# A change to a kernel

A Trainium2 kernel in Tile for eight cores. Each change is traced through the code before it is run; then its result is given, and at the end why.

## The inputs

From the reference program:

~~~python
D_MODEL = 1024
BATCH = 1
SEQ = 256
DEPTH = 2
CTX_LEN = 256
GRID_W = 64
EPS = 1e-6
N_HEADS = 8
HEAD_DIM = 64
V_DIM = 2 * HEAD_DIM
Q_WIDTH = N_HEADS * 2 * HEAD_DIM
K_WIDTH = N_HEADS * 2 * HEAD_DIM
V_WIDTH = N_HEADS * V_DIM
ATTN_WIDTH = V_WIDTH
Q_BLOCK = 128
ROPE_THETA = 10000.0
AXIS_DIM = HEAD_DIM // 2
ROPE_PAIRS = AXIS_DIM // 2
POOL_WINDOWS = (2, 4, 8, 16)
POOL_GROUPS = len(POOL_WINDOWS)
POOL_WIDTH = 512
POOL_GROUP_DIM = POOL_WIDTH // POOL_GROUPS
N_BRANCHES = 2
OFF_POOL = 0
OFF_Q = OFF_POOL + POOL_WIDTH
OFF_K = OFF_Q + Q_WIDTH
OFF_V = OFF_K + K_WIDTH
OFF_G = OFF_V + V_WIDTH
IN_WIDTH = OFF_G + N_BRANCHES * D_MODEL
D_FF = 2752
N_EXPERTS = 8
TOP_K = 2
D_FF_EXPERT = 1408
N_DENSE = (DEPTH + 1) // 2
N_MOE = DEPTH // 2
kernel_name = "hybrid_pool_diffattn_moe_dit"
_drawn_inputs = setup_float32
def setup_float32(seed: int = 0) -> dict:
    key = jax.random.key(0)
    ks = iter(jax.random.split(key, 32))
    def nrm(shape, scale):
        return jax.random.normal(next(ks), shape, jnp.float32) * scale
    D = D_MODEL
    return {
        "x": nrm((BATCH, SEQ, D), 1.0),
        "c": nrm((BATCH, D), 1.0),
        "ctx": nrm((BATCH, CTX_LEN, D), 1.0),
        "c_ctx": nrm((D,), 1.0),
        "w_mod": nrm((DEPTH, D, 6 * D), 0.5 * D ** -0.5),
        "b_mod": nrm((DEPTH, 6 * D), 0.02),
        "norm1_g": 1.0 + nrm((DEPTH, D), 0.02),
        "norm2_g": 1.0 + nrm((DEPTH, D), 0.02),
        "w_in": nrm((DEPTH, D, IN_WIDTH), D ** -0.5),
        "pool_w": nrm((DEPTH, POOL_GROUPS, POOL_GROUP_DIM, POOL_GROUP_DIM), POOL_GROUP_DIM ** -0.5),
        "pool_scale": 1.0 + nrm((DEPTH, POOL_WIDTH), 0.1),
        "lam_q1": nrm((DEPTH, HEAD_DIM), 0.1),
        "lam_k1": nrm((DEPTH, HEAD_DIM), 0.1),
        "lam_q2": nrm((DEPTH, HEAD_DIM), 0.1),
        "lam_k2": nrm((DEPTH, HEAD_DIM), 0.1),
        "subln_g": 1.0 + nrm((DEPTH, V_DIM), 0.02),
        "w_pool_proj": nrm((DEPTH, POOL_WIDTH, D), POOL_WIDTH ** -0.5),
        "w_attn_proj": nrm((DEPTH, ATTN_WIDTH, D), ATTN_WIDTH ** -0.5),
        "w_out": nrm((DEPTH, D, D), D ** -0.5),
        "ffn_w1": nrm((N_DENSE, D, D_FF), D ** -0.5),
        "ffn_w3": nrm((N_DENSE, D, D_FF), D ** -0.5),
        "ffn_w2": nrm((N_DENSE, D_FF, D), D_FF ** -0.5),
        "router_w": nrm((N_MOE, D, N_EXPERTS), D ** -0.5),
        "moe_w1": nrm((N_MOE, N_EXPERTS, D, D_FF_EXPERT), D ** -0.5),
        "moe_w3": nrm((N_MOE, N_EXPERTS, D, D_FF_EXPERT), D ** -0.5),
        "moe_w2": nrm((N_MOE, N_EXPERTS, D_FF_EXPERT, D), D_FF_EXPERT ** -0.5),
        "final_g": 1.0 + nrm((D,), 0.02),
    }
def setup_float32(seed=0):
    import zlib
    import numpy as np
    out = dict(_drawn_inputs(seed))
    spreads = {}
    factors = {'norm1_g': 5.57,
     'norm2_g': 3.097,
     'lam_q1': 5.113,
     'lam_k1': 5.009,
     'lam_q2': 5.644,
     'lam_k2': 5.085,
     'subln_g': 7.727,
     'final_g': 2.796}
    for name, (base, spread) in spreads.items():
        noise = np.random.default_rng([zlib.crc32(name.encode()), seed]).standard_normal(out[name].shape)
        drawn = base * np.exp(spread * noise) if base else spread * noise
        out[name] = __import__('jax').numpy.asarray(drawn.astype(out[name].dtype))
    for name, factor in factors.items():
        out[name] = (out[name] * factor).astype(out[name].dtype)
    return out
def setup_inputs():
    return {k: jnp.asarray(v).astype(jnp.bfloat16) for k, v in setup_float32(0).items()}
~~~

## The kernel

This version passes the check below. Parts that the changes do not touch are left out, as marked.

~~~python
import math
import ml_dtypes
import numpy as np
import concourse.bass as bass
import concourse.tile as tile
from concourse import mybir
AF = mybir.ActivationFunctionType
ALU = mybir.AluOpType
AX = mybir.AxisListType
BF = mybir.dt.bfloat16
F32 = mybir.dt.float32
HF = mybir.dt.float16
FR = mybir.dt.float32r
EPS = 1e-6
ALL = ("core_a", "core_b", "hbm")
GROUPS = [list(range(8))]
def input_shard_spec():
    col3 = (None, None, ALL)
    return {
        "w_mod": (None, ALL, None),
        "c": (None, ALL),
        "c_ctx": (ALL,),
# ... lines 23 to 32 left out
def _tables():
# ... lines 34 to 46 left out
    for p in range(128):
        ax, half, pair = (p // 32) % 2, (p // 16) % 2, p % 16
        ang = pos[ax] * inv[pair]
        c[p] = np.cos(ang)
        s[p] = np.sin(ang) * (1.0 if half == 0 else -1.0)
    t["ropec"], t["ropes"] = c, s
    oh = np.zeros((8, 128, 8), np.float32)
# ... lines 54 to 56 left out
    bp = np.zeros((4, 256, 256), np.float32)
    for g, w in enumerate((2, 4, 8, 16)):
        for q in range(256):
            lo, hi = max(0, q - w // 2), min(256, q + w // 2)
            bp[g, lo:hi, q] = 1.0 / (hi - lo)
            bp[g, q, q] -= 1.0
# ... lines 63 to 66 left out
class _Plan:
    XLAT = 2.6
    def __init__(self, issue):
        self.eng = {"pe": 0.0, "dve": 0.0, "act": 0.0, "pool": 0.0}
        self.cur, self.cure = 0.0, ""
        self.tasks, self.ev = [], {}
        self.banks, self.xs = [], []
        self.groups, self.chunks, self.done_ev = [], [], None
        self.dma_free, self.hold, self.last, self.lastt = 0.0, 0.0, None, 0.0
        self.issue = issue
    def op(self, e, c, inst):
        st = max(self.eng[e], self.cur + (0.12 if self.cure != e else 0.0))
        self.eng[e] = st + c
        self.cur, self.cure = st + c, e
        self.last, self.lastt = inst, max(self.lastt, st)
        while self.feed():
            pass
    def exchange(self, us):
        self.hold = max(self.hold, self.cur + 1.0)
        self.dma_free = max(self.dma_free, self.cur + 0.8) + us
        self.cur, self.cure = max(self.cur + 1.1 + us, self.dma_free + 0.6), ""
    def quiet(self, us):
        self.hold = max(self.hold, self.cur + us)
    def fork(self, t):
        self.save = (self.cur, self.cure)
        self.cur, self.cure = t, "pe"
    def join(self):
        r = self.cur
        self.cur, self.cure = self.save
        return r
    def add(self, gen, prio, name=None, after=()):
        self.tasks.append({"g": gen, "p": prio, "t": self.cur, "n": name, "w": tuple(after) or None, "e": ""})
    def free(self, *ps):
        self.banks += [(self.cur, p) for p in ps]
    def freex(self, x):
        self.xs.append((self.cur, x))
    def ready(self, k):
        w = k["w"]
        if w is None:
            return k["t"]
        if isinstance(w, int):
            return max(k["t"], self.banks[w - 1][0]) if len(self.banks) >= w else None
        if w == "x4":
            return max(k["t"], self.xs[0][0]) if self.xs else None
        w = (w,) if isinstance(w, str) else w
        if any(n not in self.ev for n in w):
            return None
        return max([k["t"]] + [self.ev[n] for n in w])
    def feed(self, force=False):
        if not self.chunks:
            for i, (name, conds, fn) in enumerate(self.groups):
                if all(c in self.ev for c in conds):
                    self.groups.pop(i)
                    self.chunks, self.done_ev = list(fn()), name
                    break
        if not self.chunks:
            return False
        if not force and self.lastt < max(self.dma_free - 0.9, self.hold):
            return False
        us = 0.0
        for dst, s in self.chunks.pop(0):
            self.issue(dst, s, self.last)
            n = 2.0
            for v in s.shape:
                n *= v
            us += n / 330e3 * (2 if s.shape[-1] < 256 else 1)
        self.dma_free = max(self.dma_free, self.lastt + 0.1) + us
        if not self.chunks:
            self.ev[self.done_ev] = self.dma_free + 1.8
        return True
    def fill(self, until):
        n = min(7, int(0.5 * (until - self.eng["pe"]) / 0.27))
        for _ in range(n if n >= 2 else 0):
            self.cur, self.cure = self.eng["pe"], "pe"
            self.warm()
    def run(self):
        while self.tasks:
            best = None
            for k in self.tasks:
                r = self.ready(k)
                if r is None:
                    continue
                key = max(r, self.eng["pe"] - 0.4) + 0.4 * k["p"]
                if best is None or key < best[0]:
                    best = (key, r, k)
            if best is None:
                if not self.feed(True):
                    raise RuntimeError("plan stuck: " + str([(k["n"], k["w"]) for k in self.tasks]))
                continue
            _, r, k = best
            self.fill(r)
            w, val = k["w"], None
            if isinstance(w, int):
                val = [self.banks.pop(0)[1] for _ in range(w)]
            elif w == "x4":
# ... lines 162 to 166 left out
            except StopIteration:
                self.tasks.remove(k)
                if k["n"]:
                    self.ev[k["n"]] = self.cur
class _Eng:
    def __init__(self, plan, eng, name):
        self._p, self._e, self._n = plan, eng, name
    def __getattr__(self, nm):
        f = getattr(self._e, nm)
        def g(*a, **k):
            r = f(*a, **k)
            size = 1
            for key in ("out", "in_", "in0", "rhs"):
                if key in k:
# ... lines 181 to 183 left out
                    size = max(size, n)
            if self._n == "pe":
                ap = k["rhs"]
                n = 1
# ... lines 188 to 196 left out
            elif self._n == "act":
                c = 0.06 + size * 0.00085 + (0.09 if "accum_out" in k else 0)
            else:
                half = nm in ("tensor_scalar", "tensor_copy") and all(k[q].dtype in (BF, HF) for q in ("out", "in0", "in_") if q in k)
                c = 0.06 + size * (0.0005 if half else 0.00105)
            self._p.op(self._n, c, r)
            return r
        return g
def kernel(tc, ins, outs):
# ... lines 206 to 209 left out
    with ExitStack() as st:
        W = st.enter_context(tc.sbuf_pool(name="wts", bufs=1))
        A = st.enter_context(tc.sbuf_pool(name="act", bufs=2))
        PS = st.enter_context(tc.psum_pool(name="ps", bufs=1))
        def load(dst, src, after=None, eng=None):
            d = (eng or nc.sync).dma_start(out=dst, in_=src)
            if after is not None:
                tc.add_manual_dep(d.ins, after.ins.name, mybir.DependencyInfo(mybir.DependencyClass.Sync, mybir.DependencyReason.DATA), reason="load order")
            return d
        P = _Plan(load)
        TE, DV, AC, GP = (_Eng(P, e, n) for e, n in ((nc.tensor, "pe"), (nc.vector, "dve"), (nc.scalar, "act"), (nc.gpsimd, "pool")))
        P.banks = [(0.0, PS.tile([128, 512], F32, name=f"bank{i}")) for i in range(7)]
        wbank = PS.tile([128, 512], F32, name="wbank")
        P.xs = [(0.0, W.tile([128, 8, 256], HF, name=f"xbuf{i}")) for i in range(6)]
        big = [W.tile([128, 8, 256], HF, name=f"big{i}") for i in range(2)]
        cnt = [0]
        def uid(b):
            cnt[0] += 1
            return f"{b}{cnt[0]}"
        def ps1():
            return P.banks.pop(0)[1]
        wtile = lambda shape, dt, name: W.tile(shape, dt, name=uid(name))
        identf = W.tile([128, 128], F32, name="identf")
        load(identf[:], tabs["identf"][:, :])
        rowa = W.tile([2, 128], BF, name="rowa")
        load(rowa[0:1, :], ins["c_ctx"].rearrange("(o p) -> o p", o=1), eng=nc.scalar)
        load(rowa[1:2, :], ins["c"][:, :], eng=nc.scalar)
        wmod = [W.tile([128, 6144], BF, name="wmod0", tag="wmod"), None]
        load(wmod[0][:, 0:2048], ins["w_mod"][0][:, 0:2048])
        early = W.tile([128, 11, 1024], BF, name="early", tag="m2")
        for s, nm in enumerate(("ctx", "x")):
            load(early[:, 2 * s : 2 * s + 2, :], ins[nm][0].rearrange("(t p) d -> p t d", p=128))
        rows = W.tile([34, 128], BF, name="rows")
        load(rows[0:16, :], ins["norm1_g"].rearrange("l (k p) -> (l k) p", p=128), eng=nc.gpsimd)
        load(rows[16:32, :], ins["norm2_g"].rearrange("l (k p) -> (l k) p", p=128), eng=nc.gpsimd)
        load(rows[32:34, :], ins["subln_g"][:, :], eng=nc.gpsimd)
        rowb = W.tile([96, 128], BF, name="rowb")
        load(rowb[:], ins["b_mod"].rearrange("l (k p) -> (l k) p", p=128), eng=nc.gpsimd)
        pid = nc.sync.partition_id()
        pid2 = nc.sync.snap(pid // 2)
        COLS = {"q": (0, 512, 128), "k": (128, 1536, 128), "v": (256, 2560, 128), "u": (384, 0, 64), "gp": (448, 3584, 128), "ga": (576, 4608, 128)}
        win = [W.tile([128, 8, 704], BF, name=f"win{l}", tag=f"win{l}") for l in range(2)]
        def win_chunks(l, nms, split=2):
            o_ = []
            for nm in nms:
                o, c, w = COLS[nm]
                n = 8 // split
                for i in range(split):
                    o_.append([(win[l][:, i * n : i * n + n, o : o + w], ins["w_in"][l][i * n * 128 : (i + 1) * n * 128, bass.ds(pid * w + c, w)].rearrange("(k p) c -> p k c", p=128))])
            return o_
        ident = W.tile([128, 128], BF, name="ident")
        identh = W.tile([128, 128], HF, name="identh")
        identr = W.tile([128, 128], FR, name="identr")
        perm = W.tile([128, 128], BF, name="perm")
        permr = W.tile([128, 128], FR, name="permr")
        ropec = W.tile([128, 256], F32, name="ropec")
        ropes = W.tile([128, 256], F32, name="ropes")
        bpool = W.tile([128, 2, 256], BF, name="bpool")
        onehot = W.tile([128, 8], F32, name="onehot")
        xown_t = W.tile([128, 4, 128], BF, name="xown_t")
        lamr = W.tile([1, 4, 2, 64], BF, name="lamr")
        for ch in win_chunks(0, "k", 2):
            load(*ch[0])
        onesf = W.tile([128, 128], F32, name="onesf")
        DV.memset(onesf[:], 1.0)
        wsrc = W.tile([128, 512], BF, name="wsrc")
        DV.memset(wsrc[:], 0.0)
        mhalf = W.tile([128, 4], F32, name="mhalf")
        DV.memset(mhalf[:], -0.5)
        warm = W.tile([1, 1], F32, name="warm")
        AC.activation(out=warm[:], in_=mhalf[0:1, 0:1], func=AF.Exp)
        P.warm = lambda: TE.matmul(wbank[:], lhsT=wsrc[:, 0:128], rhs=wsrc[:], start=True, stop=True)
        P.cur, P.cure, P.dma_free = 3.4, "", 7.6
        P.fill(3.4)
        DV.tensor_copy(out=ident[:], in_=identf[:])
        DV.tensor_copy(out=identh[:], in_=identf[:])
        for nm_, t_ in (("xC", 6.4), ("xL", 8.0), ("wm", 5.0), ("k0", 9.6)):
            P.ev["S" + nm_] = t_
        col = lambda nm, l: ins[nm][l].rearrange("(k p) c -> p k c", p=128)
        wap, wout, wpp, poolw, psc = [0, 0], [0, 0], [0, 0], [0, 0], [0, 0]
        def proj_loads(l, part):
            if part == 0:
                poolw[l] = W.tile([128, 4, 128], BF, name=f"poolw{l}", tag="poolw")
                wpp[l] = W.tile([128, 4, 128], BF, name=f"wpp{l}", tag="wpp")
                psc[l] = W.tile([4, 128], BF, name=f"psc{l}")
                return [
                    [(poolw[l][:], ins["pool_w"][l].rearrange("g c d -> c g d")), (psc[l][:], ins["pool_scale"][l].rearrange("(g p) -> g p", p=128))],
                    [(wpp[l][:], col("w_pool_proj", l))],
                ]
            lst, nm = ((wap, "w_attn_proj"), (wout, "w_out"))[part - 1]
            t = W.tile([128, 8, 128], BF, name=f"{nm}{l}", tag=nm)
            lst[l] = t
            return [[(t[:, i * 4 : i * 4 + 4], col(nm, l)[:, i * 4 : i * 4 + 4])] for i in range(2)]
        w13 = W.tile([128, 2, 8, 344], BF, name="w13", tag="w13")
        w2 = W.tile([128, 3, 1024], BF, name="w2")
        blk = W.tile([128, 128], F32, name="blk")
        rw = W.tile([128, 8], BF, name="rw")
        fg = W.tile([128, 256], BF, name="fg")
        def misc0():
            o_ = [[(xown_t[:, 2 * s : 2 * s + 2, :], ins[nm][0][:, bass.ds(pid * 128, 128)].rearrange("(t p) c -> p t c", p=128)) for s, nm in enumerate(("ctx", "x"))]]
            o_[0] += [(lamr[:, i], ins[nm][:, :].unsqueeze(0)) for i, nm in enumerate(("lam_q1", "lam_k1", "lam_q2", "lam_k2"))]
            return o_
        def ffn_loads():
            o_ = []
            for i, nm in enumerate(("ffn_w1", "ffn_w3")):
                src = ins[nm][0].rearrange("(k p) c -> p k c", p=128)
                o_ += [[(w13[:, i, 2 * h : 2 * h + 2], src[:, 2 * h : 2 * h + 2])] for h in range(4)]
            o_ += [[(w2[:, k, :], ins["ffn_w2"][0, k * 128 : k * 128 + 128, :])] for k in range(2)]
            o_.append([(w2[0:88, 2, :], ins["ffn_w2"][0, 256:344, :])])
            return o_
        def wmod_loads(l, c0, c1):
            if l == 1:
                wmod[1] = W.tile([128, 6144], BF, name="wmod1", tag="wmod")
            return [[(wmod[l][:, c : c + 1024], ins["w_mod"][l][:, c : c + 1024])] for c in range(c0, c1, 1024)]
        def misc1():
            return [[(rw[:], ins["router_w"][0][bass.ds(pid * 128, 128), :]), (blk[:], tabs["blk"][:, :])]
                    + [(fg[k4 * 32 : k4 * 32 + 32], ins["final_g"].rearrange("(k c) -> k c", k=4)[k4 : k4 + 1, :].to_broadcast([32, 256])) for k4 in range(4)]]
        MW = (768, 640)
        m1, m3, m2 = [0, 0], [0, 0], [0]
        def moe_up(which, h):
            lst, nm, tags = ((m1, "moe_w1", ("wmod", "win1")), (m3, "moe_w3", ("win0", "w13")))[which]
            t = W.tile([128, 8, MW[h]], BF, name=uid("mw"), tag=tags[h])
            lst[h] = t
            src = ins[nm][0, 0].rearrange("(k p) c -> p k c", p=128)[:, :, h * 768 : h * 768 + MW[h]]
            return [[(t[:, kk : kk + 1, :], src[:, kk : kk + 1, :])] for kk in range(8)]
        def moe_down():
            t = W.tile([128, 11, 1024], BF, name="m2", tag="m2")
            m2[0] = t
            src = ins["moe_w2"][0, 0].rearrange("(k p) c -> p k c", p=128)
            return [[(t[:, a : a + 1, :], src[:, a : a + 1, :])] for a in range(0, 11)]
        def early_loads():
            o_ = win_chunks(0, "q", 2)
            o_.append([(perm[:], tabs["perm"][:, :]), (ropec[:], tabs["ropec"][:, :]), (ropes[:], tabs["ropes"][:, :])])
            o_ += win_chunks(0, "vu", 2)
            o_.append([(onehot[:], tabs["onehot"][bass.ds(pid, 1)].rearrange("o p c -> (o p) c")), (bpool[:], tabs["bpool"][bass.ds(pid2, 1)].rearrange("o (t p) c -> p (o t) c", p=128))])
            return o_
        P.groups = [
            ("Learly", (), early_loads),
            ("Lg0", (), lambda: win_chunks(0, ("gp", "ga"))),
            ("Lmisc0", (), misc0),
            ("Lpool0", (), lambda: proj_loads(0, 0)),
            ("Lwap0", (), lambda: proj_loads(0, 1)),
            ("Lmod0", (), lambda: wmod_loads(0, 2048, 6144)),
            ("Lwout0", (), lambda: proj_loads(0, 2)),
# ... lines 354 to 368 left out
        def rsqrt(dst, src, mul, w):
            t = A.tile([128, 4], F32, name="rsq", tag="rsq", bufs=6)
            DV.tensor_scalar(out=t[:, 0:w], in0=src, scalar1=mul, scalar2=EPS, op0=ALU.mult, op1=ALU.add)
            GP.tensor_tensor(out=dst, in0=t[:, 0:w], in1=mhalf[:, 0:w], op=ALU.pow)
        def exch(dst, src, stream, us, **kw):
            with tc.collective(replica_groups=GROUPS, shared_outs=[dst], sems=1, stream=stream) as cc:
                (recv,) = cc.sems
                inc = cc.remote_dma_broadcast_einops(dst, src, remote_sem=recv, **kw)
                cc.wait_inc(recv, inc, acquire=[dst])
            P.exchange(us)
        def gather(dst, src, stream, us=1.46):
            exch(dst, src, stream, us, repeat="R p f -> S p R f")
        def a2a(dst, src, stream, us=1.46):
            exch(dst, src, stream, us, rearrange="R p S f -> S p R f")
        def mm8(p, w, c0, cw, h):
            for k in range(8):
                TE.matmul(p, lhsT=w[:, k, c0 : c0 + cw], rhs=h[:, k, :], start=(k == 0), stop=(k == 7))
        pc = ps1()
        TE.matmul(pc[:, 0:2], lhsT=rowa[:], rhs=ident[0:2, 0:2], start=True, stop=True)
        ccol = wtile([128, 2], F32, "ccol")
        DV.tensor_copy(out=ccol[:], in_=pc[:, 0:2])
# ... lines 390 to 395 left out
        sc = W.tile([128, 4], BF, name="sc")
        DV.tensor_copy(out=sc[:, 0:2], in_=sl[:])
        DV.tensor_tensor(out=sc[:, 2:4], in0=sl[:], in1=sc[:, 0:2], op=ALU.subtract)
        modt = [W.tile([128, 48, 2], F32, name=f"modt{l}") for l in range(2)]
        bcol = W.tile([128, 96], F32, name="bcol")
        cols = W.tile([128, 34], F32, name="cols")
        def mod(l, c0, c1):
            n = c1 - c0
            ms = W.tile([128, n, 2], F32, name=f"modsum{l}{c0}")
            mine = W.tile([128, n, 4], F32, name=f"modmine{l}{c0}")
            for a in range(0, n, 16):
                (p,) = yield 1
                for j in range(a, a + 16):
                    c = c0 + j
                    TE.matmul(p[:, 4 * (j - a) : 4 * (j - a) + 4], lhsT=wmod[l][:, c * 128 : c * 128 + 128], rhs=sc[:], start=True, stop=True)
                yield
                DV.tensor_copy(out=mine[:, a : a + 16], in_=p[:, 0:64].rearrange("p (j s) -> p j s", s=4))
                P.free(p)
                DV.tensor_tensor(out=ms[:, a : a + 16], in0=mine[:, a : a + 16, 0:2], in1=mine[:, a : a + 16, 2:4], op=ALU.add)
            P.ev[f"ms{c0}"] = P.cur
            x = yield "x4"
            al = x[:].rearrange("p r f -> p (r f)").bitcast(F32)[:, 0 : 16 * n].rearrange("p (r f) -> p r f", r=8)
            gather(al, ms[:].rearrange("p j s -> p (j s)"), f"mod{l}", 0.4)
            yield
            DV.reduce_sum(out=modt[l][:, c0:c1], in_=al.rearrange("p r (j s) -> p j s r", s=2), axis=AX.X)
            P.freex(x)
            bm = bcol[:, 48 * l + c0 : 48 * l + c1]
            DV.tensor_tensor(out=modt[l][:, c0:c1], in0=modt[l][:, c0:c1], in1=bm.unsqueeze(2).to_broadcast([128, n, 2]), op=ALU.add)
        def modpart(l, part, s):
            return modt[l][:, part * 8 : part * 8 + 8, s]
        xt = lambda i: early[:, i, :]
        rdg = [[None, None] for _ in range(4)]
        gs1 = [W.tile([128, 8], F32, name=f"gs1{s}") for s in range(2)]
        ss = W.tile([128, 4], F32, name="ss0")
        rs0 = W.tile([128, 4], F32, name="rs0")
        def stats0(s):
            for i in (2 * s, 2 * s + 1):
                junk = early[:, 8 + i % 2, :]
                if i % 2 == 0:
                    AC.activation(out=junk, in_=xt(i), func=AF.Square, accum_out=ss[:, i : i + 1])
                else:
                    DV.scalar_tensor_tensor(out=junk, in0=xt(i), scalar=1.0, in1=xt(i), op0=ALU.mult, op1=ALU.mult, accum_out=ss[:, i : i + 1])
            yield
            rsqrt(rs0[:, 2 * s : 2 * s + 2], ss[:, 2 * s : 2 * s + 2], 1.0 / 1024, 2)
            yield
            for i in (2 * s, 2 * s + 1):
                d32 = A.tile([128, 128], F32, name="d32", tag="dgx")
                DV.tensor_scalar(out=d32[:], in0=identf[:], scalar1=rs0[:, i : i + 1], scalar2=None, op0=ALU.mult)
                hi = W.tile([128, 128], HF, name=f"rdh{i}")
                DV.tensor_copy(out=hi[:], in_=d32[:])
                lo = W.tile([128, 128], HF, name=f"rdl{i}")
                DV.tensor_tensor(out=lo[:], in0=d32[:], in1=hi[:], op=ALU.subtract)
                rdg[i] = [hi, lo]
        def small_cols():
            (p,) = yield 1
            TE.matmul(p[:, 0:34], lhsT=rows[:], rhs=ident[0:34, 0:34], start=True, stop=True)
            TE.matmul(p[:, 64:160], lhsT=rowb[:], rhs=ident[0:96, 0:96], start=True, stop=True)
            yield
            DV.tensor_copy(out=cols[:], in_=p[:, 0:34])
            DV.tensor_copy(out=bcol[:], in_=p[:, 64:160])
            P.free(p)
        def gs1_task():
            for s in range(2):
                DV.scalar_tensor_tensor(out=gs1[s][:], in0=modpart(0, 1, s), scalar=1.0, in1=cols[:, 0:8], op0=ALU.add, op1=ALU.mult)
            yield
        hT = big
        def htask(s):
            def evac(k2, p, t):
                for kk in range(2):
                    k = 2 * k2 + kk
                    sh = modpart(0, 0, s)[:, k : k + 1]
                    P.fork(t)
                    if kk == 0:
                        AC.activation(out=hT[s][:, k, :], in_=p[:, 0:256], func=AF.Identity, scale=gs1[s][:, k : k + 1], bias=sh)
                    else:
                        DV.tensor_scalar(out=hT[s][:, k, :], in0=p[:, 256:512], scalar1=gs1[s][:, k : k + 1], scalar2=sh, op0=ALU.mult, op1=ALU.add)
                    r = P.join()
                P.free(p)
                return r
            todo = []
            for k2 in range(4):
                (p,) = yield 1
                for kk in range(2):
                    k = 2 * k2 + kk
                    for i in range(2):
                        for h in range(2):
                            c = kk * 256 + i * 128
                            TE.matmul(p[:, c : c + 128], lhsT=xt(2 * s + i)[:, k * 128 : k * 128 + 128], rhs=rdg[2 * s + i][h][:], start=(h == 0), stop=(h == 1))
                todo.append((k2, p, P.cur))
                if k2 == 1:
                    yield ("gs1",)
                if k2 >= 1:
                    evac(*todo.pop(0))
            yield
            P.cur = evac(*todo.pop(0))
        nlam = W.tile([128, 2], F32, name="nlam")
        subc = W.tile([128, 2], F32, name="subc")
        lam0 = [0.8 - 0.6 * math.exp(-0.3 * l) for l in range(2)]
        def lam_task():
            lp = A.tile([1, 2, 2, 64], F32, name="lp", bufs=1)
            lv = lamr[:].rearrange("o (a b) l d -> o a b l d", b=2)
            DV.tensor_tensor(out=lp[:], in0=lv[:, :, 0], in1=lv[:, :, 1], op=ALU.mult)
            ls = wtile([1, 2, 2], F32, "ls")
# ... lines 499 to 506 left out
            (p,) = yield 1
            TE.matmul(p[:, 0:2], lhsT=onesf[0:1, :], rhs=nl[:], start=True, stop=True)
            yield
            DV.tensor_copy(out=nlam[:], in_=p[:, 0:2])
            P.free(p)
            for l in range(2):
                DV.tensor_scalar(out=subc[:, l : l + 1], in0=cols[:, 32 + l : 33 + l], scalar1=1.0 - lam0[l], scalar2=None, op0=ALU.mult)
        wc = [0, 0]
        def pool_weights(l):
            (p,) = yield 1
            for g in range(4):
                TE.matmul(p[:, g * 128 : g * 128 + 128], lhsT=poolw[l][:, g, :], rhs=ident[:], start=True, stop=True)
            yield
            pw = A.tile([128, 4, 128], BF, name="pw", tag="pw", bufs=1)
            AC.copy(out=pw[:], in_=p[:].rearrange("p (g c) -> p g c", g=4))
            P.free(p)
            (p,) = yield 1
            TE.matmul(p[:, 0:4], lhsT=psc[l][:], rhs=ident[0:4, 0:4], start=True, stop=True)
            yield
            scol = wtile([128, 4], F32, "scol")
            DV.tensor_copy(out=scol[:], in_=p[:, 0:4])
            P.free(p)
            pwT = A.tile([128, 4, 128], HF, name="pwT", tag="pwT", bufs=1)
            for g in range(4):
                DV.tensor_scalar(out=pwT[:, g, :], in0=pw[:, g, :], scalar1=scol[:, g : g + 1], scalar2=None, op0=ALU.mult)
            wc[l] = W.tile([64, 8, 128], HF, name=f"wc{l}", tag="wc")
            for hh in range(2):
                (p2,) = yield 1
                for r in range(4):
                    rr = hh * 4 + r
                    TE.matmul(p2[0:64, r * 128 : r * 128 + 128], lhsT=pwT[:, rr // 2, (rr % 2) * 64 : (rr % 2) * 64 + 64], rhs=wpp[l][:, rr // 2, :], start=True, stop=True)
                yield
                AC.copy(out=wc[l][:, hh * 4 : hh * 4 + 4, :], in_=p2[0:64, :].rearrange("p (r c) -> p r c", r=4))
                P.free(p2)
        def shf16(l, part):
            t = W.tile([128, 8, 2], HF, name=uid("shf"))
            DV.tensor_copy(out=t[:], in_=modt[l][:, part * 8 : part * 8 + 8, :])
            return t
        def bias_cols(res, sh, tiles, ss_=(0, 1)):
            sh = sh()
            n, w_ = len(tiles), len(ss_)
            t = W.tile([128, n, w_], F32, name=uid("bias"))
            th_ = W.tile([128, n, w_], F32, name=uid("biash"))
            DV.memset(t[:], 0.0)
            for a in range(0, n, 4):
                (p,) = yield 1
                grp = tiles[a : a + 4]
                for j, (w, c0, cw) in enumerate(grp):
                    for k in range(8):
                        TE.matmul(p[0:cw, w_ * j : w_ * j + w_], lhsT=w[:, k, c0 : c0 + cw], rhs=sh[:, k, ss_[0] : ss_[-1] + 1], start=(k == 0), stop=(k == 7))
                yield
                if all(cw == 128 for _, _, cw in grp):
                    DV.tensor_copy(out=t[:, a : a + len(grp)], in_=p[:, 0 : w_ * len(grp)].rearrange("p (j s) -> p j s", s=w_))
                else:
                    for j, (w, c0, cw) in enumerate(grp):
                        DV.tensor_copy(out=t[0:cw, a + j], in_=p[0:cw, w_ * j : w_ * j + w_])
                P.free(p)
            DV.tensor_scalar(out=th_[:], in0=t[:], scalar1=0.5, scalar2=None, op0=ALU.mult)
            res += [t, th_]
        def rope_in(p, ca, sa, scale, tag):
            t1 = A.tile([128, 256], FR, name="rp1", tag="rp1" + tag)
            t2 = A.tile([128, 256], FR, name="rp2", tag="rp2" + tag)
            DV.scalar_tensor_tensor(out=t1[:], in0=p, scalar=scale, in1=ca, op0=ALU.mult, op1=ALU.mult)
            DV.scalar_tensor_tensor(out=t2[:], in0=p, scalar=scale, in1=sa, op0=ALU.mult, op1=ALU.mult)
            return t1, t2
        def ropemm(p2, t1, t2):
            TE.matmul(p2[:, 0:256], lhsT=identr[:], rhs=t1[:], start=True, stop=False)
            TE.matmul(p2[:, 0:256], lhsT=permr[:], rhs=t2[:], start=False, stop=True)
        Z = {}
        def zqk0(key, h, nm, rope, scale):
            (p,) = yield 1
            mm8(p[:, 0:256], win[0], COLS[nm][0], 128, h)
            r = W.tile([128, 256], FR, name=uid(nm), tag=f"{nm}{key[2]}")
# ... lines 580 to 592 left out
        def zv(l, s, h, pool, rs=None, vb=None):
            cw = 192 if pool else 128
            vs, us = [], []
            for tt in range(2):
# ... lines 597 to 600 left out
                v = W.tile([128, 128], HF, name=uid("v"), tag=f"v{s}{tt}")
# ... lines 602 to 606 left out
                if pool:
                    u = W.tile([128, 64], HF, name=uid("u"))
# ... lines 609 to 622 left out
            mt = A.tile([64, 256], HF, name="mt", tag="mt")
# ... lines 624 to 629 left out
        def gates(l, s, h, rb=None, bz=None):
            for i, nm in enumerate(("gp", "ga")):
# ... lines 632 to 634 left out
                t = A.tile([128, 256], HF, name="thg", tag="thg", bufs=2)
                if rb is None:
                    AC.activation(out=t[:], in_=p[:, 0:256], func=AF.Tanh, scale=0.5)
                else:
                    t0 = A.tile([128, 256], F32, name="gt0", tag="gt0")
# ... lines 640 to 642 left out
                g = W.tile([128, 256], HF, name=uid("g"), tag=f"g{s}{i}")
# ... lines 644 to 647 left out
        def att(l, s, qt, qT, ks):
            nk = 2 * len(ks)
            tg = f"{s}{qt}"
            sm = A.tile([128, 2], F32, name="sm", tag="sm" + tg)
# ... lines 652 to 657 left out
            nm = A.tile([128, 2], F32, name="nm", tag="nm" + tg)
            for m in range(2):
                DV.reduce_max(out=nm[:, m : m + 1], in_=pq[m][:, 0 : nk * 128], axis=AX.X, negate=True)
                e = A.tile([128, nk * 128], HF, name="e", tag=f"e{m}{tg}", bufs=1)
# ... lines 662 to 665 left out
            rc = A.tile([128, 2], F32, name="rc", tag="rc" + tg)
            DV.reciprocal(out=rc[:], in_=sm[:])
            rt = A.tile([128, 1], F32, name="rt", tag="rt" + tg)
            DV.scalar_tensor_tensor(out=rt[:], in0=rc[:, 1:2], scalar=sm[:, 0:1], in1=nlam[:, l : l + 1], op0=ALU.mult, op1=ALU.mult)
            dg = A.tile([128, 128], HF, name="dg", tag="dg" + tg, bufs=1)
# ... lines 671 to 676 left out
            aT = A.tile([128, nk * 128], HF, name="aT", tag="aT" + tg, bufs=1)
# ... lines 678 to 689 left out
            j = A.tile([128, 128], F32, name="jo", tag="jo")
            hs = A.tile([128, 1], F32, name="hs", tag="hs" + tg)
            AC.activation(out=j[:], in_=po[:, 0:128], func=AF.Square, scale=rc[:, 0:1], accum_out=hs[:])
            rs = A.tile([128, 1], F32, name="rs", tag="rs" + tg)
            rsqrt(rs[:], hs[:], 1.0 / 128, 1)
            yield
            f = A.tile([128, 1], F32, name="f", tag="f" + tg)
            DV.tensor_tensor(out=f[:], in0=rs[:], in1=rc[:, 0:1], op=ALU.mult)
            on = A.tile([128, 128], HF, name="on", tag="on" + tg, bufs=1)
# ... lines 699 to 705 left out
        PG = {}
        def merge_pool(l, s):
            x = Z["m", l, s]
            (p,) = yield 1
            for r in range(8):
                TE.matmul(p[:, 0:256], lhsT=wc[l][:, r, :], rhs=x[0:64, r, :], start=(r == 0), stop=(r == 7))
            P.freex(x)
            yield
            t1 = W.tile([128, 256], F32, name=uid("pg"), tag=f"pg{s}")
            DV.tensor_tensor(out=t1[:], in0=p[:, 0:256], in1=Gt[l, s, 0][:], op=ALU.mult)
            P.free(p)
            PG[l, s] = t1
# ... lines 718 to 733 left out
        xown = [W.tile([128, 256], F32, name=f"xown{s}", tag=f"xown{s}") for s in range(2)]
        def xown_task():
            for s in range(2):
                (p,) = yield 1
                for t in range(2):
                    TE.matmul(p[:, t * 128 : t * 128 + 128], lhsT=xown_t[:, 2 * s + t, :], rhs=ident[:], start=True, stop=True)
                yield
                DV.tensor_copy(out=xown[s][:], in_=p[:, 0:256])
                P.free(p)
        XM = {}
        def merge(l, s, xo):
# ... lines 745 to 752 left out
            t2 = A.tile([128, 256], F32, name="mt2", tag="mt2")
            DV.tensor_tensor(out=t2[:], in0=p[:, 0:256], in1=Gt[l, s, 1][:], op=ALU.mult)
            P.free(p)
            y = A.tile([128, 256], HF, name="y", tag="y")
# ... lines 757 to 765 left out
            xn_ = W.tile([128, 256], F32, name=uid("xo"))
# ... lines 767 to 769 left out
        SP = {}
        def spread(key, xo, gso, stream, extra=None):
            xb = A.tile([128, 256], HF, name="xb", tag="xb")
# ... lines 773 to 779 left out
            sq = A.tile([128, 256], F32, name="sq", tag="sq")
# ... lines 781 to 791 left out
            sall = W.tile([128, 8, w], F32, name=uid("sall"))
# ... lines 793 to 796 left out
            rs = W.tile([128, 2], F32, name=uid("rsx"))
# ... lines 798 to 800 left out
            for tt in range(2):
                dg = A.tile([128, 128], F32, name="dgx", tag=f"dgs{tt}")
# ... lines 803 to 808 left out
            rb = W.tile([128, 256], F32, name=uid("rb"), tag="rb" + stream)
# ... lines 810 to 812 left out
        def glu(us, key, tiles, bias, ubuf, rbe):
            h = SP[key][0]
            def evac(j, pa, pb, cw, t0):
# ... lines 816 to 818 left out
                u1 = A.tile([128, 256], HF, name="u1r", tag="u1r", bufs=3)
                DV.tensor_tensor(out=u1[0:cw, :], in0=pa[0:cw, 0:256], in1=rb[0:cw, :], op=ALU.mult)
                t = A.tile([128, 256], HF, name="gt", tag="gt", bufs=3)
                AC.activation(out=t[0:cw, :], in_=u1[0:cw, :], func=AF.Tanh, scale=0.5, bias=bh[0][0:cw])
                u3 = A.tile([128, 256], HF, name="u3r", tag="u3r", bufs=3)
                DV.tensor_tensor(out=u3[0:cw, :], in0=pb[0:cw, 0:256], in1=rb[0:cw, :], op=ALU.mult)
                P.free(pa, pb)
                w_ = A.tile([128, 256], HF, name="gw", tag="gw", bufs=3)
                DV.tensor_scalar(out=w_[0:cw, :], in0=t[0:cw, :], scalar1=0.5, scalar2=0.5, op0=ALU.mult, op1=ALU.add)
                g_ = A.tile([128, 256], HF, name="gg", tag="gg", bufs=3)
# ... lines 829 to 833 left out
            todo = []
            for j, (wa, wb, c0, cw, need) in enumerate(tiles):
                yield need
                pa, pb = yield 2
                mm8(pa[0:cw, 0:256], wa(), c0, cw, h)
                mm8(pb[0:cw, 0:256], wb(), c0, cw, h)
                if todo:
                    evac(*todo.pop(0))
# ... lines 842 to 850 left out
        def bcols(bias, j, s):
            t, th_ = bias
            return (t[:, 2 * j, s : s + 1], t[:, 2 * j + 1, s : s + 1]), (th_[:, 2 * j, s : s + 1],)
        def ffn(s):
            us = []
            tl = [(lambda: w13[:, 0], lambda: w13[:, 1], c0, cw, ("Lffn",)) for c0, cw in ((0, 128), (128, 128), (256, 88))]
            yield from glu(us, f"f{s}", tl, lambda j: bcols(bias0, j, s), A.tile([128, 3, 256], HF, name="uf", tag=f"uf{s}", bufs=1), (f"sp0{s}", "bias0"))
            send = big[s]
            todo = []
            def evac(d, p, t0):
                P.fork(t0)
                if d % 2:
                    AC.copy(out=send[:, d, :], in_=p[:, 0:256])
                else:
                    DV.tensor_copy(out=send[:, d, :], in_=p[:, 0:256])
                P.free(p)
                return P.join()
            for d in range(8):
                (p,) = yield 1
                for kk, cw in enumerate((128, 128, 88)):
                    TE.matmul(p[:, 0:256], lhsT=w2[0:cw, kk, d * 128 : d * 128 + 128], rhs=us[kk][0:cw, :], start=(kk == 0), stop=(kk == 2))
                if todo:
                    evac(*todo.pop(0))
                todo.append((d, p, P.cur))
                if d == 5:
                    P.quiet(1.6)
            P.ev[f"ffn{s}"] = P.cur
            yield
            P.cur = evac(*todo.pop(0))
# ... lines 880 to 887 left out
            t = W.tile([128, 256], F32, name=uid("x1"), tag=f"xown{s}")
# ... lines 889 to 891 left out
        vb = W.tile([128, 2, 128], F32, name="vb")
        bqk = []
        def vb_task():
            wl = win[1]
            (p,) = yield 1
            for s in range(2):
                for k in range(8):
                    TE.matmul(p[:, s * 128 : s * 128 + 128], lhsT=shn[0][:, k, s : s + 1].to_broadcast([128, 128]), rhs=wl[:, k, 256:384], start=(k == 0), stop=(k == 7))
            yield
            DV.tensor_copy(out=vb[:], in_=p[:, 0:256].rearrange("p (s c) -> p s c", s=2))
            P.free(p)
        def bqk_task():
            for i, scale in ((0, 0.125), (1, 1.0)):
                t1 = A.tile([128, 256], FR, name="rp1", tag="rp1")
                t2 = A.tile([128, 256], FR, name="rp2", tag="rp2")
# ... lines 907 to 911 left out
                t = W.tile([128, 256], F32, name=uid("bqk"))
# ... lines 913 to 915 left out
        def kC1():
            xx = SP["C1"][0]
            (p,) = yield 1
            mm8(p[:, 0:256], win[1], 128, 128, xx)
            yield ("spC1", "bz")
            t0 = A.tile([128, 256], F32, name="kc0", tag="gt0")
            DV.tensor_tensor(out=t0[:], in0=p[:, 0:256], in1=SP["C1"][1][:], op=ALU.mult)
            P.free(p)
            kC = W.tile([128, 256], FR, name="kC1", tag="k0")
            AC.activation(out=kC[:], in_=t0[:], func=AF.Identity, bias=bz[0][:, 1, 0:1])
            Z["k", 1, 0] = kC
        rc_rs = [W.tile([128, 256], F32, name="rcL"), W.tile([128, 256], F32, name="rsnL")]
        def rcl_task():
            for i, t in enumerate((ropec, ropes)):
                DV.tensor_tensor(out=rc_rs[i][:], in0=t[:], in1=SP["L1"][1][:], op=ALU.mult)
            yield
        def qkL1(i, c0, scale, nm):
            (p,) = yield 1
            mm8(p[:, 0:256], win[1], c0, 128, SP["L1"][0])
            yield ("rcl", "bqk")
            t1, t2 = rope_in(p[:, 0:256], rc_rs[0][:], rc_rs[1][:], scale, "")
# ... lines 937 to 940 left out
            r = W.tile([128, 256], FR, name=uid("qk1"), tag=nm + "1")
            DV.tensor_tensor(out=r[:], in0=p2[:, 0:256], in1=bqk[i][:], op=ALU.add)
            P.free(p2)
            Z[nm, 1, 1] = r
        def zv1(s):
            key = names[s] + "1"
            yield from zv(1, s, SP[key][0], s == 1, SP[key][2], vb[:, s])
        def gates1():
            yield from gates(1, 1, SP["L1"][0], SP["L1"][1], bz[1])
        def perm_task():
            DV.tensor_copy(out=identr[:], in_=identf[:])
            DV.tensor_copy(out=permr[:], in_=perm[:])
            yield
        def seq(*gs):
            for g in gs:
                yield from g
        def after(names_, mk, n=None):
            if names_:
                yield tuple(names_)
            yield from mk()
        def T(name, prio, deps, mk):
            P.add(after(deps, mk), prio, name)
        def shf(lst, l, part):
            def f():
                lst.append(shf16(l, part))
                return lst[0]
            return f
        for l, s in ((0, 0), (0, 1), (1, 1)):
            aown[l, s] = W.tile([128, 256], HF, name=f"aown{l}{s}")
        T("mod0a", 0, ("Swm",), lambda: mod(0, 0, 16))
        T("st0", 0, ("SxC",), lambda: stats0(0))
        T("st1", 0.5, ("SxL",), lambda: stats0(1))
        T("cols", 0, (), small_cols)
        T("gs1", 0, ("mod0a", "cols"), gs1_task)
        T("hC", 1, ("st0",), lambda: htask(0))
        T("hL", 1, ("st1",), lambda: htask(1))
        T("perm", 1, ("gs1", "Learly"), perm_task)
        for s in (0, 1):
            S_ = names[s]
            T(f"k0{s}", 0, ("h" + S_, "Sk0") + (("perm",) if s else ()), lambda s=s: zqk0(("k", 0, s), hT[s], "k", s == 1, 1.0))
        T("q01", 0, ("hL", "perm"), lambda: zqk0(("q", 0, 1), hT[1], "q", True, 0.125))
        T("q00", 1, ("hC", "Learly"), lambda: zqk0(("q", 0, 0), hT[0], "q", False, 0.125))
        T("z0", 0.5, ("hC", "Learly"), lambda: zv(0, 0, hT[0], True))
        T("z1", 0.5, ("hL", "Learly"), lambda: zv(0, 1, hT[1], True))
        T("nlam", 1, ("cols", "Lmisc0", "hC", "hL"), lam_task)
        for s in (1, 0):
            T(f"gates{s}", 2, ("hC", "hL", "Lg0"), lambda s=s: gates(0, s, hT[s]))
        for s in (1, 0):
            ks = [("k", 0, j) for j in range(s + 1)]
            for qt in range(2):
                T(f"at0{s}{qt}", 0 + (1 - s), (f"q0{s}",) + tuple(f"k0{j}" for j in range(s + 1)), lambda s=s, qt=qt, ks=ks: att(0, s, qt, ("q", 0, s), ks))
        T("wc0", 2, ("Lpool0",), lambda: pool_weights(0))
        T("mod0b", 2, ("Lmod0",), lambda: mod(0, 16, 48))
        T("own0", 2, ("mod0b", "cols"), lambda: own_task(0))
        T("xown", 2, ("Lmisc0",), xown_task)
        for s in (1, 0):
            T(f"pg0{s}", 1.5, ("wc0", f"z{s}", f"g0{s}0"), lambda s=s: merge_pool(0, s))
        for s in (1, 0):
            pr = 0 if s else 1
            T(f"mg{s}", pr, (f"at0{s}0", f"at0{s}1"), lambda s=s: merge(0, s, xown[s]))
            T(f"sp0{s}", pr, (f"mg{s}",), lambda s=s: spread(f"f{s}", XM[0, s], own[0][1][:, 1, s : s + 1], names[s]))
            T(f"x1{s}", pr, (f"xf{s}",), lambda s=s: ffn(s))
        T("bias0", 1.5, ("Lffn", "mod0b"), lambda: bias_cols(bias0, shf(sh2, 0, 3), [(w13[:, i], c0, cw) for c0, cw in ((0, 128), (128, 128), (256, 88)) for i in range(2)]))
        T("mod1", 2, ("Lmod1",), lambda: mod(1, 0, 48))
        T("own1", 2, ("mod1", "cols"), lambda: own_task(1))
        T("bz", 2, ("mod1", "Lwin1k", "Lwin1g"), lambda: bias_cols(bz, shf(shn, 1, 0), [(win[1], c, 128) for c in (0, 128, 448, 576)]))
        T("vb", 2, ("bz",), vb_task)
# ... lines 1008 to 1022 left out
        def z1free():
            P.freex(SP["C1"][0])
            P.freex(SP["L1"][0])
            return
            yield
        T("z1all", 0, ("kC1", "zC1", "kL1", "qL1", "zL1", "gates1_", "vb", "bz"), z1free)
        moe_tiles = [(0, i * 128, 128) for i in range(6)] + [(1, i * 128, 128) for i in range(5)]
        def moe_list(h):
            o_ = []
            for q, c0, cw in moe_tiles:
                if q == h:
                    o_ += [(m1[q][:], c0, cw), (m3[q][:], c0, cw)]
            return o_
        def biasm_task(h):
            yield from bias_cols(biasm[h], (shf(sh21, 1, 3) if not sh21 else (lambda: sh21[0])), moe_list(h), (1,))
        T("bm0", 2, ("mod1", "Lm1a", "Lm3a"), lambda: biasm_task(0))
        T("bm1", 2, ("bm0", "Lm1b", "Lm3b"), lambda: biasm_task(1))
        rwx = W.tile([128, 2, 8], F32, name="rwx")
        def rw_task():
            DV.tensor_scalar(out=rwx[:, 0], in0=rw[:], scalar1=own[1][1][:, 1, 1:2], scalar2=None, op0=ALU.mult)
            DV.tensor_scalar(out=rwx[:, 1], in0=rw[:], scalar1=own[1][0][:, 3, 1:2], scalar2=None, op0=ALU.mult)
            yield
        T("rwx", 2, ("own1", "Lmisc1"), rw_task)
        def extra(p):
            x = XM[1, 1]
            for tt in range(2):
                TE.matmul(p[:, 2 + 8 * tt : 10 + 8 * tt], lhsT=x[:, tt * 128 : tt * 128 + 128], rhs=rwx[:, 0], start=True, stop=True)
            TE.matmul(p[:, 18:26], lhsT=onesf[:], rhs=rwx[:, 1], start=True, stop=True)
            return 26
        T("spM", 0, ("mgL1", "rwx"), lambda: spread("M", XM[1, 1], own[1][1][:, 1, 1:2], "L", extra))
        gb = W.tile([128, 256], F32, name="gb")
        def route():
            _, rb, rs, tot = SP["M"]
            dgs = []
            for tt in range(2):
# ... lines 1058 to 1078 left out
                dg = A.tile([128, 128], F32, name="dgx", tag=f"dgs{tt}")
# ... lines 1080 to 1083 left out
            for tt in range(2):
                TE.matmul(pg[:, tt * 128 : tt * 128 + 128], lhsT=onesf[:], rhs=dgs[tt][:], start=True, stop=True)
            yield
            AC.copy(out=gb[:], in_=pg[:, 0:256])
            P.free(pg)
        T("gb", 2, ("spM",), route)
        def moe():
            us = []
            def bias(j):
                h, jj = (0, j) if j < 6 else (1, j - 6)
                return bcols(biasm[h], jj, 0)
            tl = [(lambda q=q: m1[q], lambda q=q: m3[q], c0, cw, (("Lm1a", "Lm3a"), ("Lm1b", "Lm3b", "bm1"))[q]) for q, c0, cw in moe_tiles]
            yield from glu(us, "M", tl, bias, W.tile([128, 11, 256], HF, name="um", tag="w2"), ("spM", "bm0"))
            yield ("gb", "Lm2")
# ... lines 1098 to 1101 left out
            def evac(d, p, t0):
                g, k4 = d % 2, d // 2
                t = A.tile([128, 256], F32, name="ft", tag="mt2")
                DV.scalar_tensor_tensor(out=t[:], in0=p[:, 0:256], scalar=m5[:, d : d + 1], in1=gb[:], op0=ALU.mult, op1=ALU.mult)
                P.free(p)
                sv = big[g][:, 0:4].rearrange("p a f -> p (a f)").rearrange("p (s k t) -> p s k t", s=8, k=4)
                DV.scalar_tensor_tensor(out=sv[:, :, k4, :], in0=v8(XM[1, 1][:]), scalar=onehot[:, d : d + 1], in1=v8(t[:]), op0=ALU.mult, op1=ALU.add)
            rc_ = []
            def xch(g):
                x = P.xs.pop(0)[1]
                xv = x[:, 0:4].rearrange("p a f -> p (a f)").rearrange("p (r f) -> p r f", r=8)
                sv = big[g][:, 0:4].rearrange("p a f -> p (a f)").rearrange("p (s f) -> p s f", s=8)
                a2a(xv, sv, names[g], 0.73)
                rc_.append(xv)
# ... lines 1116 to 1129 left out
            for g in range(2):
# ... lines 1131 to 1134 left out
                j = A.tile([128, 128], F32, name="jf", tag="jf")
# ... lines 1136 to 1141 left out
            of = W.tile([128, 256], BF, name="of")
# ... lines 1143 to 1152 left out
~~~

## The check

Each version is built for the chip and then run in the instruction-level simulator with its race detector on. The run must end, and the outputs must be finite and agree with the reference within bounds. A version can fail by a data race, a semaphore race, a deadlock, NaN or inf, wrong values, a read of memory that it has not written, or a refusal by the build. The simulator fills memory that was never written with NaN and refuses most reads of bytes that still belong to an earlier tile. Tile gives a tile its slot at its first write; tiles of one tag take their slots in the order in which the code first writes them, while other ready work may be reordered; a deadlock over slots is found when the kernel is built.

## Change 1, to the kernel above

~~~diff
--- before.py
+++ after.py
@@ -74,12 +74,13 @@
         self.groups, self.chunks, self.done_ev = [], [], None
         self.dma_free, self.hold, self.last, self.lastt = 0.0, 0.0, None, 0.0
         self.issue = issue
+        self.early = False
     def op(self, e, c, inst):
         st = max(self.eng[e], self.cur + (0.12 if self.cure != e else 0.0))
         self.eng[e] = st + c
         self.cur, self.cure = st + c, e
         self.last, self.lastt = inst, max(self.lastt, st)
-        while self.feed():
+        while self.early and self.feed():
             pass
     def exchange(self, us):
         self.hold = max(self.hold, self.cur + 1.0)
@@ -134,8 +135,13 @@
         if not self.chunks:
             self.ev[self.done_ev] = self.dma_free + 1.8
         return True
+    def urgent(self, name):
+        while name not in self.ev:
+            self.feed(True)
+        self.early = True
     def fill(self, until):
-        n = min(7, int(0.5 * (until - self.eng["pe"]) / 0.27))
+        gap = until - self.eng["pe"]
+        n = min(7, int(0.4 * gap / 0.27)) if gap > 1.5 else 0
         for _ in range(n if n >= 2 else 0):
             self.cur, self.cure = self.eng["pe"], "pe"
             self.warm()
@@ -283,7 +289,7 @@
         P.fill(3.4)
         DV.tensor_copy(out=ident[:], in_=identf[:])
         DV.tensor_copy(out=identh[:], in_=identf[:])
-        for nm_, t_ in (("xC", 6.4), ("xL", 8.0), ("wm", 5.0), ("k0", 9.6)):
+        for nm_, t_ in (("xC", 6.4), ("xL", 8.0), ("wm", 5.0), ("rows", 8.6), ("k0", 9.6)):
             P.ev["S" + nm_] = t_
         col = lambda nm, l: ins[nm][l].rearrange("(k p) c -> p k c", p=128)
         wap, wout, wpp, poolw, psc = [0, 0], [0, 0], [0, 0], [0, 0], [0, 0]
@@ -307,7 +313,6 @@
         fg = W.tile([128, 256], BF, name="fg")
         def misc0():
             o_ = [[(xown_t[:, 2 * s : 2 * s + 2, :], ins[nm][0][:, bass.ds(pid * 128, 128)].rearrange("(t p) c -> p t c", p=128)) for s, nm in enumerate(("ctx", "x"))]]
-            o_[0] += [(lamr[:, i], ins[nm][:, :].unsqueeze(0)) for i, nm in enumerate(("lam_q1", "lam_k1", "lam_q2", "lam_k2"))]
             return o_
         def ffn_loads():
             o_ = []
@@ -341,6 +346,7 @@
             o_ = win_chunks(0, "q", 2)
             o_.append([(perm[:], tabs["perm"][:, :]), (ropec[:], tabs["ropec"][:, :]), (ropes[:], tabs["ropes"][:, :])])
             o_ += win_chunks(0, "vu", 2)
+            o_[2] += [(lamr[:, i], ins[nm][:, :].unsqueeze(0)) for i, nm in enumerate(("lam_q1", "lam_k1", "lam_q2", "lam_k2"))]
             o_.append([(onehot[:], tabs["onehot"][bass.ds(pid, 1)].rearrange("o p c -> (o p) c")), (bpool[:], tabs["bpool"][bass.ds(pid2, 1)].rearrange("o (t p) c -> p (o t) c", p=128))])
             return o_
         P.groups = [
@@ -412,10 +418,11 @@
                 DV.tensor_copy(out=mine[:, a : a + 16], in_=p[:, 0:64].rearrange("p (j s) -> p j s", s=4))
                 P.free(p)
                 DV.tensor_tensor(out=ms[:, a : a + 16], in0=mine[:, a : a + 16, 0:2], in1=mine[:, a : a + 16, 2:4], op=ALU.add)
-            P.ev[f"ms{c0}"] = P.cur
             x = yield "x4"
             al = x[:].rearrange("p r f -> p (r f)").bitcast(F32)[:, 0 : 16 * n].rearrange("p (r f) -> p r f", r=8)
             gather(al, ms[:].rearrange("p j s -> p (j s)"), f"mod{l}", 0.4)
+            if c0 + l == 0:
+                P.urgent("Learly")
             yield
             DV.reduce_sum(out=modt[l][:, c0:c1], in_=al.rearrange("p r (j s) -> p j s r", s=2), axis=AX.X)
             P.freex(x)
@@ -970,7 +977,7 @@
         T("mod0a", 0, ("Swm",), lambda: mod(0, 0, 16))
         T("st0", 0, ("SxC",), lambda: stats0(0))
         T("st1", 0.5, ("SxL",), lambda: stats0(1))
-        T("cols", 0, (), small_cols)
+        T("cols", 0, ("Srows",), small_cols)
         T("gs1", 0, ("mod0a", "cols"), gs1_task)
         T("hC", 1, ("st0",), lambda: htask(0))
         T("hL", 1, ("st1",), lambda: htask(1))
~~~

### Trace

1. Hunks in order.
- `_Plan.__init__`, `op`: new flag `early`; `op` feeds loads only once it is true.
- `urgent(name)`: forced feeding, then `early = True`. `fill`: fewer warm matmuls into `wbank`.
- `P.ev`: a new entry "Srows" at 8.6.
- `misc0` loses the four `lamr` loads; `early_loads` gains them in `o_[2]`.
- `mod`: the event `ms{c0}` goes; `P.urgent("Learly")` follows the first gather.
- Task "cols" now waits for "Srows". It writes `cols` [128,34] and `bcol` [128,96].

2. Can `urgent` loop for ever? `c0 + l == 0` holds only for `mod(0, 0, 16)`; the other calls give 16 and 1. `feed(True)` takes the first group whose conditions are met, and ("Learly", (), early_loads) is first with none. Its chunks number 2 (q) + 1 (perm, rope) + 4 (v, u) + 1 (onehot, bpool) = 8. The eighth pop empties `chunks` and sets `ev["Learly"]`. The loop ends. `issue` receives `self.last`, an instruction already traced, so the manual dependency points backwards.

3. Is `lamr` written before `lam_task`? `o_[2]` is indexed after the v and u chunks are appended, but index 2 is still the perm/rope list, since q fills 0 and 1. Destination `lamr[:, i]` is [1,2,64] and the source is [2,64] unsqueezed, as before. `lam_task` waits for "Lmisc0", a later group without conditions, so Learly has been issued by then. This closes.

4. Does withholding loads starve a reader? `perm_task`, `q00`, `z0` and `z1` name "Learly"; `k01` and `q01` name "perm", which names it. If nothing is ready, `run` calls `feed(True)` whatever `early` holds. No starvation.

5. `fill`: the first call has a gap of about 3.4, giving int(0.4*3.4/0.27) = 5 warm matmuls. `wbank` has its own bank and no printed reader. It alters only the number of these warm matmuls and the planned times.

6. The event `ms{c0}`: the printed groups and tasks do not name it. The rest of the group list and some tasks are left out, so a use there cannot be seen; no finding is drawn.

7. "cols" moves from ready at once to ready at 8.6. Who reads what it writes? `gs1` names "cols", and so do `own0`, `own1` and `nlam`. But the tail of `mod` reads it too: `bm = bcol[:, 48 * l + c0 : 48 * l + c1]`, then `DV.tensor_tensor(... in1=bm...)`. `mod0a` waits only for "Swm". Nothing names "cols" for it, so only planned times put the write of `bcol[:, 0:16]` ahead of that read in the trace. Before the change "cols" had no wait and priority 0, far ahead of the tail.

8. When does the tail of `mod0a` come up? It starts at 5.0 with sixteen 4-column matmuls. The PE cost in `__getattr__` is left out. The 0.27 in `fill` for a 512-column matmul suggests 512/2400 = 0.21 plus about 0.06, so roughly 0.06 each and about 1.0 in all: near 6.0. The DVE copy and add (64 and 32 elements, about 0.13 and 0.1, plus a 0.12 crossing) give `cur` of about 6.3 at the gather. This estimate is not certain.

9. `exchange(0.4)` from 6.3: `dma_free` is still 7.6, because `op` no longer feeds. It becomes max(7.6, 7.1) + 0.4 = 8.0, and `cur` = max(6.3 + 1.5, 8.0 + 0.6) = 8.6. `urgent` then pushes `dma_free` on, but `feed` does not touch `cur`. So the tail is ready at 8.6, the very value given to "Srows".

10. Which goes first at 8.6? Both have priority 0, so the keys are equal, also when `eng["pe"] - 0.4` exceeds 8.6. `if best is None or key < best[0]` keeps the earlier list entry, and `mod0a` is added first. Even if it were not, "cols" needs its bank, its matmuls and a further `yield` before `DV.tensor_copy(out=bcol[:], in_=p[:, 64:160])`, which puts that copy near 8.8. The tail at 8.6 still precedes it. The read of `bcol` is then traced before any write of it.

11. Can Tile repair that order? Dependencies follow the trace: a read traced first gives a write-after-read edge to the later copy, not a read-after-write. The first access to `bcol` would be a read of bytes that nothing has written, and the tile has no slot before its first write.

12. What would defeat this? If the sixteen matmuls end after 6.4, `st0` (ready at 6.4) may take DVE first. Its DVE half runs from about 7.54 to 8.67, since ACT's square lasts about 1.0 from 6.4. The copies in `mod0a` would then wait for DVE, the gather would start near 8.9, and the tail would come near 10.7, after "cols". That needs about 0.09 per small matmul, or a prelude ending later than 5.0 (its middle lines are left out). So the fault depends on hidden costs, though the estimate falls on the failing side.

13. Bank starvation: `hC` and `hL` each hold two banks while waiting for "gs1", four of seven. `mod0a` and `cols` take one each. That fits.

14. Weighing: `urgent`, the `lamr` move and the fill change close. The unordered read of `bcol` in `mod(0, 0, 16)` is the first fault met. By the estimated plan it precedes the write, through a tie at 8.6 that list order gives to `mod0a`. The forecast is a read of never-written memory, with doubt left by the hidden cost lines.

Verdict before the run: it reads memory that it has not written, or goes out of bounds (chance of passing: 40 in 100).

### Result

The version read memory that it had not written, or went out of bounds.

~~~text
concourse.bass_interp.WorkerFailure: Worker process crashed during simulation: 1 (exit code 1)
Worker 1 raised RuntimeError: Attempt to read data for sbuf tensor bcol_185 (id: 48) accessed memory that's uninitialized
~~~

## Trying a fix

Steps 7 to 11 hold: `bcol_185` is the tile `bcol` of step 7, read by worker 1 before "cols" wrote it. The tail of `mod` must name "cols". The layer-0 `att` tasks read `nlam` with no printed wait, so they name "nlam" too.

~~~diff
--- before.py
+++ after.py
@@ -424,5 +424,5 @@
             if c0 + l == 0:
                 P.urgent("Learly")
-            yield
+            yield ("cols",)
             DV.reduce_sum(out=modt[l][:, c0:c1], in_=al.rearrange("p r (j s) -> p j s r", s=2), axis=AX.X)
             P.freex(x)
@@ -996,5 +996,5 @@
             ks = [("k", 0, j) for j in range(s + 1)]
             for qt in range(2):
-                T(f"at0{s}{qt}", 0 + (1 - s), (f"q0{s}",) + tuple(f"k0{j}" for j in range(s + 1)), lambda s=s, qt=qt, ks=ks: att(0, s, qt, ("q", 0, s), ks))
+                T(f"at0{s}{qt}", 0 + (1 - s), (f"q0{s}", "nlam") + tuple(f"k0{j}" for j in range(s + 1)), lambda s=s, qt=qt, ks=ks: att(0, s, qt, ("q", 0, s), ks))
         T("wc0", 2, ("Lpool0",), lambda: pool_weights(0))
         T("mod0b", 2, ("Lmod0",), lambda: mod(0, 16, 48))
~~~

The `bcol` add is now traced after the copy in `small_cols`, whatever the planned times. No cycle arises: "cols" names only "Srows", and "nlam" needs no attention task. The tail of `mod` holds an x buffer but no bank, and `hC` and `hL` hold at most four of seven banks, so "cols" gets one. The remaining risk is a second unordered read in left-out lines, or a slot order disturbed by the later attention tasks. Chance of passing: 85 in 100.

The patched version passed the check.

The run tested both edits together. By the code it is `yield ("cols",)` that puts the copy into `bcol` ahead of its read in `mod`; the patched version was not run on a chip. "Steps 7 to 11 hold" goes too far: steps 8 and 9 estimate, and the tie "at 8.6" stays unconfirmed. The "nlam" wait guesses at left-out lines of `att` and was not tested alone. It puts the whole attention task behind "nlam" in the trace, though of the printed lines only the one that writes `rt` reads `nlam`; a wait just before that line would order the read as well.

## Why change 1 failed

Tile takes dependencies from the traced order: a read traced before the write gets no producer edge, only a later copy behind it. Before the change, "cols" was ready at once, and only that early planned time kept its copy ahead of the tail of `mod`.

A chip would be harmed too: by the code, `modt` would add whatever bytes `bcol` held before the copy, giving wrong shifts and scales (not run).

The trace in hindsight. The forecast was right. Step 7 decided it, and step 11 drew the consequence correctly. Steps 8 and 9 rest on a guessed PE cost and on the left-out prelude, as steps 8 and 12 say, and step 12 leaves the order open. The result settles that doubt: the read did come first. It does not confirm the tie at 8.6 in step 10, since other times give the same order. Step 6 rested on left-out lines; the patched version does not restore that event, and it passes.

To carry over. When a task in a time-planned trace is given a later ready time, check every buffer it writes for a reader in a task that does not wait for it, directly or through another task; planned times alone had kept `bcol` written before `mod` read it.
